# A change to a kernel

A Trainium2 kernel in raw Bass. Each change is traced through the code before it is run; then its result is given, and at the end why.

## The inputs

From the reference program:

~~~python
D_MODEL = 2048
BATCH = 1
SEQ = 256
DEPTH = 2
MEM_TOKENS = 256
EPS = 1e-6
ROPE_THETA = 10000.0
Q_BLOCK = 128
MLA_HEADS = D_MODEL // 256
QK_NOPE_DIM = 128
QK_ROPE_DIM = 64
QK_HEAD_DIM = QK_NOPE_DIM + QK_ROPE_DIM
V_HEAD_DIM = 128
Q_LORA_RANK = D_MODEL // 4
KV_LORA_RANK = D_MODEL // 8
MLA_WIDTH = MLA_HEADS * V_HEAD_DIM
CONV_WIDTH = D_MODEL // 4
CONV_K = 3
MEM_HEADS = 4
MEM_HEAD_DIM = D_MODEL // 16
MEM_WIDTH = MEM_HEADS * MEM_HEAD_DIM
MIX_WIDTH = MLA_WIDTH + CONV_WIDTH + MEM_WIDTH
IN_SPLITS = (Q_LORA_RANK, KV_LORA_RANK, QK_ROPE_DIM, CONV_WIDTH, CONV_WIDTH, CONV_WIDTH, MEM_WIDTH, MIX_WIDTH)
IN_COLS = Q_LORA_RANK + KV_LORA_RANK + QK_ROPE_DIM + 3 * CONV_WIDTH + MEM_WIDTH + MIX_WIDTH
DEPTH_2 = 1
GRID_W = 64
CTX_LEN = 256
N_MIXERS = 3
N_MOD = 6
MLP_HIDDEN = 4 * D_MODEL
NORM_EPS = 1e-6
FNET_GROUPS = 8
FNET_GROUP_DIM = D_MODEL // FNET_GROUPS
HGRN_EXPAND = 128
HGRN_HEADS = D_MODEL // HGRN_EXPAND
HGRN_DK = HGRN_EXPAND
HGRN_CHUNK = 16
def setup_inputs(seed=0):
    out = dict(first_inputs(seed))
    for name, value in second_inputs(seed + 1).items():
        if name != "x":
            out[name + "_2"] = value
    return out
def setup_inputs(seed=0):
    import zlib
    import numpy as np
    out = dict(_drawn_inputs(seed))
    spreads = {}
    factors = {'q_norm_g': 8.0, 'kv_norm_g': 8.0, 'mem_norm_g': 8.0, 'b_mod_2': 6.4, 'norm_g_2': 4.31}
    for name, (base, spread) in spreads.items():
        noise = np.random.default_rng([zlib.crc32(name.encode()), seed]).standard_normal(out[name].shape)
        drawn = base * np.exp(spread * noise) if base else spread * noise
        out[name] = __import__('jax').numpy.asarray(drawn.astype(out[name].dtype))
    for name, factor in factors.items():
        out[name] = (out[name] * factor).astype(out[name].dtype)
    return out
~~~

## The kernel

This version passes the check below. Parts that the changes do not touch are left out, as marked.

~~~python
from contextlib import ExitStack
import concourse.bass as bass
from concourse import mybir
F32 = mybir.dt.float32
F32R = mybir.dt.float32r
I32 = mybir.dt.int32
BF16 = mybir.dt.bfloat16
ALU = mybir.AluOpType
ACT = mybir.ActivationFunctionType
AX_X = mybir.AxisListType.X
P = 128
D = 2048
SEQ = 256
MT = SEQ // P
KT = D // P
DEPTH = 2
HEADS, NOPE, ROPE, VD = 8, 128, 64, 128
QHEAD = NOPE + ROPE
QL, KVL = 512, 256
QLT, KVT = QL // P, KVL // P
CW = 512
CT = CW // P
MH = 4
EPS = 1e-6
NMOD = 6
MODCOLS = NMOD * D
C_Q = 0
C_KV = C_Q + QL
C_GB = C_KV + KVL + ROPE
C_GC = C_GB + CW
C_XIN = C_GC + CW
C_QM = C_XIN + CW
C_GATE = C_QM + MH * P
UNITW = 2048
RAW = 4
HIR = 4
CREDIT = 8
AHEAD = 3
LO_POOL = 4
GROUPS = (
    [("mem", "MEM", 512, 8, 4), ("qlat", "FM", 512, 4, 4), ("kvlat", "FM", 384, 4, 4),
     ("gc", "FM", 512, 4, 4)]
    + [("uq", "UQ", 384, 1, 4)] * 4 + [("ukv", "UKV", 512, 1, 2)] * 4
    + [("xin", "FM", 512, 4, 4), ("gb", "FM", 512, 4, 4), ("qmem", "FM", 512, 4, 4)]
    + [("gate", "FM", 512, 4, 4)] * 4 + [("wo", "TM", 512, 4, 4)] * 4
)
NG = len(GROUPS)
UNIT_AT = [sum(g[3] for g in GROUPS[:i]) for i in range(NG + 1)]
LU = UNIT_AT[-1]
LH = 2 * LU
H_AT = [2 * u for u in UNIT_AT]
G_OF = {name: i for i, name in reversed(list(enumerate(g[0] for g in GROUPS)))}
assert LU % RAW == 0 and LH % HIR == 0 and NG % 2 == 1
def acc_of(g):
    return (g + 1) % 2
def group_of(s):
    return max(g for g in range(NG) if H_AT[g] <= s)
ACT_READS = [0, 0] + [g for g in range(1, NG) if GROUPS[g][0] not in ("xin", "gb")]
DVE_READS = [g for g in range(NG) if GROUPS[g][0] in ("uq", "xin", "gb", "gate", "wo")]
ACC_CREDIT = 2
MK_END = H_AT[1] - 2
READS_ACT, READS_DVE = len(ACT_READS), len(DVE_READS)
MCH = MODCOLS // 512 // DEPTH
MU = MCH * KT // 2
MRING = 3
MOD_LEAD = 4
def mod_unit(s):
    return MOD_AT.index(s) if s in MOD_AT else None
GATE_PART = (2, 0, 1, 3)
QK_AT = [59 + 3 * h for h in range(HEADS)] + [84 + 3 * h for h in range(MH)]
NH = HEADS + MH
PT_LAG, PV_LAG = 4, 6
SUM_LAG, ROT_LAG, ROW_LAG, HI_LAG = 2, 4, 7, 8
C_CONV = 2 * KT + QLT + KVT
G_CONST = C_CONV + 3 * CT + 10
X_AT = 0
X_T_AT = 9
LAT_AT = (H_AT[G_OF["gc"] - 1], H_AT[G_OF["gc"]] + 1)
MOD_PAUSE = [*range(H_AT[G_OF["uq"]], H_AT[G_OF["xin"]] + 2), LAT_AT[1] + SUM_LAG, H_AT[G_OF["wo"] + 1] - 1, H_AT[G_OF["wo"] + 2] - 1,
             *(h + 1 for h in H_AT[G_OF["gate"] + 1:G_OF["gate"] + 5])]
MOD_AT = [s for s in range(H_AT[1], LH - 6) if s not in MOD_PAUSE][:MU]
assert len(MOD_AT) == MU
M3_BUSY = [q + PV_LAG for q in QK_AT] + [LAT_AT[1] + ROW_LAG]
MOD_T_AT = [min(t for t in range(MOD_AT[8 * c + 7] + 6, LH) if t - 1 not in M3_BUSY and t not in M3_BUSY) for c in range(MCH)]
MEM_AT = {f: 4 * (f // 4 - 1) + f % 4 // 2 for f in range(4, KT)}
MEM_HEAD = {f: LH - 10 + 2 * f for f in range(4)}
ENDED = {H_AT[g + 1]: g for g in range(NG)}
PI = 3.1415925
INV_TURN = 0.15915494309189535
ROUNDER = 12582912.0
TURN_PARTS = (6.28125, 0.001934051513671875, 1.255422830581665e-06, 2.430840251310684e-10)
def half_of(s):
    g = GROUPS[group_of(s)]
    return g[2] * g[4] // 2
def build_program(nc, x, memt, positions, small, w_in, w_uq, w_ukv, w_mk, w_mv, w_o, post_g,
                  consts, rope_c, dft, cvec, bmod, ng2, w_mod, w_fnet, w_mlp_in, w_mlp_out, out):
    scratch = nc.dram_tensor("mod_rows", [2 * KT, P], F32).ap()
    ctx = ExitStack()
    with ctx:
        origin = nc.sbuf_base + (-nc.sbuf_base) % 64
        def at(name, shape, kb, dt=F32):
            return nc.alloc_sbuf_tensor_at(name, shape, dt, offset=origin + int(kb * 1024))
        def sem(name):
            return ctx.enter_context(nc.semaphore(name))
# ... lines 105 to 111 left out
        X = at("X", [P, MT, D], 112)
        A = 128
# ... lines 114 to 119 left out
        U = at("U", [P, CT, SEQ + 2], A + 6)
# ... lines 121 to 123 left out
        O = at("O", [P, KT, SEQ], A + 12)
# ... lines 125 to 127 left out
        V = at("V", [P, MT, HEADS * VD], A + 41)
# ... lines 129 to 148 left out
        AB = at("AB", [P, KT, SEQ], 32)
# ... lines 150 to 165 left out
        R = at("R", [P, 2 * KT], m + 1.4375)
# ... lines 167 to 172 left out
        SS, MS, RS = 0, 4, 8
        LS, LM, LR = 12, 16, 20
        NM, RSUM, RINV = 24, 28, 32
        PS = 36
        OS, OM, OR = 44, 46, 48
        POW, EPSC, MX = 50, 52, 54
        modS = at("modS", [P, 4 * MCH], m + 2.25)
        assert origin + (m + 2.4375) * 1024 <= nc.sbuf_top
        acc = [ctx.enter_context(nc.psum_tensor(f"acc{i}", [P, 1024], F32)) for i in range(2)]
        M = [ctx.enter_context(nc.psum_tensor(f"M{i}", [P, 512], F32)) for i in range(4)]
        MODCOL = 480
        raw_in = [sem(f"raw_in{i}") for i in range(RAW)]
        hi_ready, lo_ready = sem("hi_ready"), sem("lo_ready")
        half_used = sem("half_used")
        acc_act, acc_dve = sem("acc_act"), sem("acc_dve")
        ident_in, x_in, small_in, post_in = map(sem, ("ident_in", "x_in", "small_in", "post_in"))
        mem_in = [sem(f"mem_in{i}") for i in range(4)]
        memr_in = [sem(f"memr_in{i}") for i in range(2)]
        vec_in, rope_in, c_in, dft_in = map(sem, ("vec_in", "rope_in", "c_in", "dft_in"))
        ones_set, pow_set = sem("ones_set"), sem("pow_set")
        rope_step, ang_ready, sin_ready, c_exp = map(sem, ("rope_step", "ang_ready", "sin_ready", "c_exp"))
        lo_pool = sem("lo_pool")
        sq_step, pool_step = sem("sq_step"), sem("pool_step")
        mem_sq, mem_add, mem_sum, mem_ss, mem_rstd, mem_rot, mem_T, mem_row, mem_xn, mem_hi, mem_lo = map(sem, (
            "mem_sq", "mem_add", "mem_sum", "mem_ss", "mem_rstd", "mem_rot", "mem_T", "mem_row", "mem_xn", "mem_hi", "mem_lo"))
        x_ss, x_rstd, x_xn, x_T, x_hi, x_lo = map(sem, ("x_ss", "x_rstd", "x_xn", "x_T", "x_hi", "x_lo"))
        residual_done = sem("residual_done")
        LN = ("raw", "sq", "sum", "ss", "rstd", "rot", "row", "val", "hi", "lo")
        lat = [{n: sem(f"{w}_{n}") for n in LN} for w in ("q", "kv")]
        swap_in, rope_prod, rope_out, conv_step = map(sem, ("swap_in", "rope_prod", "rope_out", "conv_step"))
        S_ready, mx_ready, nm_ready, exp_ready, inv_ready, P_ready, PT_done, PT_out, PV_done, o_out = map(sem, (
            "S_ready", "mx_ready", "nm_ready", "exp_ready", "inv_ready", "P_ready", "PT_done", "PT_out", "PV_done", "o_out"))
        g_tanh, y_val, y_hi, y_lo = map(sem, ("g_tanh", "y_val", "y_hi", "y_lo"))
        row_sq, o_ss, o_rstd, x_new, zero_set = map(sem, ("row_sq", "o_ss", "o_rstd", "x_new", "zero_set"))
        mod_in = [sem(f"mod_in{i}") for i in range(MRING)]
        mod_used, mod_step, mod_T, mod_out, mod_done = map(sem, ("mod_used", "mod_step", "mod_T", "mod_out", "mod_done"))
        r_ready, r_T, rows_ready, rows_out = map(sem, ("r_ready", "r_T", "rows_ready", "rows_out"))
        row_in = [sem(f"row_in{i}") for i in range(2)]
        csx_ready, ab_ps, ab_out, ab_val, f_ps, f_pq, f_mix, f_hi, f_lo = map(sem, (
            "csx_ready", "ab_ps", "ab_out", "ab_val", "f_ps", "f_pq", "f_mix", "f_hi", "f_lo"))
        x2_T, x2_rot, x2_row, x2_rowed, x2_val, x2_shifted, x2_hi, x2_lo, x2_lo_pool = map(sem, ("x2_T", "x2_rot", "x2_row", "x2_rowed", "x2_val", "x2_shifted", "x2_hi", "x2_lo", "x2_lo_pool"))
        m_rel, m_sq, m_hi, m_lo = map(sem, ("m_rel", "m_sq", "m_hi", "m_lo"))
        fin_step = sem("fin_step")
        stored = sem("stored")
        FN_H, ML_H = DEPTH * LH, DEPTH * LH + 32
        LO0 = DEPTH * (LH - LH // LO_POOL)
        ACT0 = DEPTH * READS_ACT + ACC_CREDIT
        DVE0 = DEPTH * READS_DVE + ACC_CREDIT
        DVE1 = DVE0 + 4
        def load_unit(sp, base, u, dst, src):
            sp.wait_ge(half_used, base + 2 * (u - RAW) + 2 + CREDIT)
            sp.dma_start(dst, src).then_inc(raw_in[u % RAW], 16)
        def weight_rows(w, k0, nk, c0, n):
            return w[k0 * P:(k0 + nk) * P, c0:c0 + n].rearrange("(k p) n -> p k n", p=P)
        def slot(u, nk, n):
            return raw[u % RAW][:, 0:nk * n].rearrange("p (k n) -> p k n", k=nk)
        def split_hi(act, base, s, n):
            u = s // 2
            act.wait_ge(raw_in[u % RAW], 2 * base + 16 * (u // RAW + 1))
            act.wait_ge(half_used, base + s - HIR + 1 + CREDIT)
            nc.scalar.activation(whi[s % HIR][:, 0:n], raw[u % RAW][:, (s % 2) * n:(s % 2) * n + n],
                                 ACT.Copy).then_inc(hi_ready, 1)
        def split_lo(engine, unit, base, s, n, done):
            u = s // 2
            engine.wait_ge(hi_ready, base + s + 1)
            part = slice((s % 2) * n, (s % 2) * n + n)
            unit.tensor_tensor(wlo[u % RAW][:, part], raw[u % RAW][:, part],
                               whi[s % HIR][:, 0:n].bitcast(F32), ALU.subtract).then_inc(done, 1)
        def of_pool(s):
            return s % LO_POOL == LO_POOL - 1
        def mm(o, a, b, start, stop):
            return nc.tensor.matmul(o, a, b, start=start, stop=stop, skip_group_check=True)
        def halves(s, width, nk):
            n = nk * width
            hi = whi[s % HIR][:, 0:n].rearrange("p (k n) -> p k n", n=width)
            lo = wlo[s // 2 % RAW][:, (s % 2) * n:(s % 2) * n + n].rearrange("p (k n) -> p k n", n=width)
            return hi, lo
        def fm_half(s, ps, act_in, cols, k0, nk, first, last, width):
            hi, lo = halves(s, width, nk)
            ah, al = act_in
            for kk in range(nk):
                k = k0 + kk
                for t, col in enumerate(cols):
                    o = ps[:, t * SEQ:(t + 1) * SEQ]
                    mm(o, col(hi[:, kk, :]), ah[:, k, :], first and kk == 0 and t % 2 == 0, False)
                    mm(o, col(hi[:, kk, :]), al[:, k, :], False, False)
                    w = mm(o, col(lo[:, kk, :]), ah[:, k, :], False, last and kk == nk - 1)
            return w
        def tm_half(s, ps, act_in, k0, nk, first, last, width):
            hi, lo = halves(s, width, nk)
            ah, al = act_in
            for kk in range(nk):
                k = k0 + kk
                for t in range(MT):
                    o = ps[:, t * width:(t + 1) * width]
                    tok = slice(t * P, (t + 1) * P)
                    mm(o, ah[:, k, tok], hi[:, kk, :], first and kk == 0, False)
                    mm(o, ah[:, k, tok], lo[:, kk, :], False, False)
                    w = mm(o, al[:, k, tok], hi[:, kk, :], False, last and kk == nk - 1)
            return w
        def ukv_half(s, ps, k, first, last):
            hi, lo = halves(s, 512, 1)
            fm_half(s, ps, (kvh, kvl), [lambda w: w[:, 0:NOPE], lambda w: w[:, 256:256 + NOPE]], k, 1, first, last, 512)
            def vcols(w):
                return w[:, 0, :].rearrange("p (h c) -> p h c", h=2)[:, :, NOPE:NOPE + VD]
            for t in range(MT):
                o = ps[:, 512 + t * SEQ:512 + (t + 1) * SEQ].rearrange("p (h c) -> p h c", h=2)
                tok = slice(t * P, (t + 1) * P)
                mm(o, kvh[:, k, tok], vcols(hi), first and t == 0, False)
                mm(o, kvh[:, k, tok], vcols(lo), False, False)
                w = mm(o, kvl[:, k, tok], vcols(hi), False, last)
            return w
        four = [lambda w, t=t: w[:, t * P:(t + 1) * P] for t in range(4)]
        def bank(g):
            return acc[g // 2][:, g % 2 * 512:(g % 2 + 1) * 512] if g < 4 else M[g - 4][:, :]
        block = ctx.enter_context(nc.Block())
        @block.sync
        def _(sp):
# ... lines 291 to 293 left out
            with sp.Fori(0, DEPTH) as l:
                def load_mem(b):
                    sp.dma_start(memr[:, b % 2, :, :], memt[4 * b:4 * b + 4].rearrange("k p n -> p k n")).then_inc(memr_in[b % 2], 16)
                def of_layer(w):
                    return w[bass.ds(l, 1)].rearrange("a k n -> (a k) n")
                w_mod_l = w_mod.rearrange("k (l n) -> l k n", l=DEPTH)[bass.ds(l, 1)].rearrange("a k n -> (a k) n")
                def load_mods(u):
                    for s in (2 * u - MOD_LEAD, 2 * u - MOD_LEAD + 1):
                        j = mod_unit(s)
                        if j is not None:
                            sp.wait_ge(mod_used, l * MU + j + 1)
                            sp.dma_start(modw[j % MRING][:, :].rearrange("p (k n) -> p k n", k=2),
                                         weight_rows(w_mod_l, 2 * (j % 8), 2, 512 * (j // 8), 512)).then_inc(mod_in[j % MRING], 16)
# ... lines 307 to 311 left out
                for g, (name, kind, width, units, nk) in enumerate(GROUPS):
                    w, c0 = src[name]
                    for i in range(units):
                        u = UNIT_AT[g] + i
                        if kind == "MEM":
                            load_unit(sp, l * LH, u, slot(u, nk, width), weight_rows(mem_w[i % 2], i // 2 * nk, nk, 0, width))
                            for b in (2, 3):
                                if u == 2 * b - 2:
# ... lines 320 to 323 left out
                        if name == "gate":
                            c0 = C_GATE + (GATE_PART[g - G_OF[name]] - (g - G_OF[name])) * width
                        load_unit(sp, l * LH, u, slot(u, nk, width),
                                  weight_rows(w, i * nk, nk, c0 + (g - G_OF[name]) * width, width))
                        load_mods(u)
# ... lines 329 to 352 left out
            with sp.Fori(0, 4) as q:
                w1 = w_mlp_in.rearrange("k (q n) -> q k n", q=4)[bass.ds(q, 1)].rearrange("a k n -> (a k) n")
                w2 = w_mlp_out.rearrange("(q k) n -> q k n", q=4)[bass.ds(q, 1)].rearrange("a k n -> (a k) n")
                for n in range(8):
                    for i in range(4):
                        u = 4 * n + i
                        load_unit(sp, ML_H + 64 * q, u, slot(u, 4, 512),
                                  weight_rows(w1 if n < 4 else w2, 4 * i, 4, 512 * (n % 4), 512))
            for i in range(2 * MT):
                sp.wait_ge(x_new, 2 * DEPTH + 4 + i + 1)
                t, c = i // 2, slice(i % 2 * (D // 2), (i % 2 + 1) * (D // 2))
                sp.dma_start(out[t * P:(t + 1) * P, c], X[:, t, c]).then_inc(stored, 16)
            sp.wait_ge(stored, 32 * MT)
        @block.gpsimd
        def _(pool):
            nc.gpsimd.memset(ones[:, :], 1.0).then_inc(ones_set, 1)
            nc.gpsimd.memset(sc[:, POW:POW + 2], -0.5).then_inc(pow_set, 1)
            nc.gpsimd.memset(sc[:, EPSC:EPSC + 2], EPS).then_inc(pow_set, 1)
            nc.gpsimd.memset(otok[:, :, :], 0.0).then_inc(zero_set, 1)
            pool.wait_ge(pow_set, 2)
            def rstd(s0, m0, r0, step, done, n=2):
                nc.gpsimd.tensor_tensor(sc[:, m0:m0 + n], sc[:, s0:s0 + n], sc[:, EPSC:EPSC + n], ALU.add).then_inc(pool_step, 1)
                pool.wait_ge(pool_step, step)
                nc.gpsimd.tensor_tensor(sc[:, r0:r0 + n], sc[:, m0:m0 + n], sc[:, POW:POW + n], ALU.pow).then_inc(done, 1)
            pool.wait_ge(mem_ss, 1)
            rstd(SS, MS, RS, 1, mem_rstd)
            pool.wait_ge(mem_row, 1)
            for f in range(8):
                nc.gpsimd.tensor_tensor(memr[:, f // 4, f % 4, :], memx[:, f, :], mrow[:, :], ALU.mult).then_inc(mem_xn, 1)
            with pool.Fori(0, DEPTH) as l:
                def norm_mem(b, n):
                    pool.wait_ge(memr_in[b % 2], 32 * l + 16 * n)
                    for i in range(4):
                        own = memr[:, b % 2, i, :]
                        nc.gpsimd.tensor_tensor(own, own, mrow[:, :], ALU.mult).then_inc(mem_xn, 1)
                for s in range(LH):
                    if s == 0:
                        pool.wait_ge(o_ss, l + 1)
                        rstd(OS, OM, OR, l * 4 + 2, o_rstd)
                    if of_pool(s + AHEAD):
                        split_lo(pool, nc.gpsimd, l * LH, s + AHEAD, half_of(s + AHEAD), lo_pool)
                    if s == 0:
                        norm_mem(2, 1)
                    if s == X_AT + 3:
                        pool.wait_ge(x_ss, l + 1)
                        rstd(SS + 2, MS + 2, RS + 2, l * 4 + 3, x_rstd)
                    if s == 4:
                        norm_mem(3, 1)
                    for i in range(2):
                        if s == LAT_AT[i] + SUM_LAG + 1:
                            pool.wait_ge(lat[i]["ss"], l + 1)
                            rstd(LS + 2 * i, LM + 2 * i, LR + 2 * i, l * 4 + 4 + i, lat[i]["rstd"])
                    if s == MEM_HEAD[0] - 4:
                        norm_mem(0, 2)
                        norm_mem(1, 2)
            n = DEPTH * 4 + 1
            pool.wait_ge(o_ss, DEPTH + 1)
            rstd(OS, OM, OR, n + 1, o_rstd)
            for t in range(MT):
                pool.wait_ge(sq_step, 2 * DEPTH + t + 2)
                rstd(SS + 2 + t, MS + 2 + t, RS + 2 + t, n + 2 + t, x_rstd, 1)
            pool.wait_ge(o_ss, DEPTH + 2)
            rstd(OS, OM, OR, n + 4, o_rstd)
            pool.wait_ge(x_ss, DEPTH + 2)
            rstd(SS + 2, MS + 2, RS + 2, n + 5, x_rstd)
            for f in range(1, KT, 2):
                pool.wait_ge(x2_hi, f + 1)
                nc.gpsimd.tensor_tensor(Hlo[:, f, :], vtmp[:, f % 4, :], Hhi[:, f, :].bitcast(F32), ALU.subtract).then_inc(x2_lo_pool, 1)
            pool.wait_ge(x_new, 2 * DEPTH + 4)
            nc.gpsimd.memset(otok[:, :, :], 0.0).then_inc(zero_set, 1)
            pool.wait_ge(o_ss, DEPTH + 3)
            rstd(OS, OM, OR, n + 6, o_rstd)
        @block.scalar
        def _(act):
            def squares(src, c, at_step, done, ready=None, ready_at=0):
                for t in range(MT):
                    act.wait_ge(sq_step, at_step + t + 1)
                    if ready is not None:
                        act.wait_ge(ready, ready_at + t + 1)
                    w = nc.scalar.activation(junk[:, :], src[:, t, :], ACT.Square, scale=D ** -0.5, accum_out=sc[:, c + t:c + t + 1])
                    w.then_inc(sq_step, 1)
                act.wait_ge(sq_step, at_step + MT + 1)
                act.sem_inc(done, 1)
            def flat(ap):
                return ap.rearrange("p h n -> p (h n)")
            def row_squares(tiles, n):
                for t in range(MT):
                    q = junk[:, t * 512 + 1024 * (n % 2):(t + 1) * 512 + 1024 * (n % 2)]
                    w = nc.scalar.activation(q, tiles[t], ACT.Square, scale=D ** -0.5,
                                             accum_out=sc[:, PS + 4 * t + n:PS + 4 * t + n + 1])
                    w.then_inc(row_sq, 1)
            def round_mem(base, of_layer, f):
                act.wait_ge(mem_xn, of_layer + f + 1)
                if f >= 8:
                    act.wait_ge(half_used, base + 4 * (f // 4 - 2) + 3 + f % 4 // 2 + CREDIT)
                nc.scalar.activation(memh[:, f % 8, :], memr[:, f // 4 % 2, f % 4, :], ACT.Copy,
                                     scale=gs[:, KT + f:KT + f + 1]).then_inc(mem_hi, 1)
# ... lines 450 to 461 left out
            act.sem_inc(acc_act, ACC_CREDIT)
            for s in range(AHEAD):
                split_hi(act, 0, s, 1024)
            act.wait_ge(mem_T, 1)
# ... lines 466 to 474 left out
            with act.Fori(0, DEPTH) as l:
                base = l * LH
                for s in range(LH + 1):
                    if s < LH:
                        split_hi(act, base, s + AHEAD, half_of((s + AHEAD) % LH))
                    if s in MOD_T_AT:
                        c = MOD_T_AT.index(s)
# ... lines 482 to 485 left out
                    for h in range(NH):
                        b = h % 2
                        if s == QK_AT[h]:
                            act.wait_ge(nm_ready, l * NH + h + 1)
                            scale = float(QHEAD if h < HEADS else P) ** -0.5
                            for t in range(MT):
                                w = nc.scalar.activation(prob[:, b, t, :], M[b][:, t * SEQ:(t + 1) * SEQ], ACT.Exp, scale=scale,
# ... lines 493 to 498 left out
                        if s == QK_AT[h] + PV_LAG:
                            act.wait_ge(PV_done, l * NH + h + 1)
                            nc.scalar.activation(O[:, h if h < HEADS else h + CT, :], M[3][:, 0:SEQ], ACT.Copy).then_inc(o_out, 1)
                    for f in MEM_AT:
                        if s == MEM_AT[f]:
# ... lines 504 to 515 left out
                    for w, nt in ((0, QLT), (1, KVT)):
                        if s == LAT_AT[w] + HI_LAG:
                            act.wait_ge(lat[w]["val"], l + 1)
                            o, i = (qlh, 0) if w == 0 else (kvh, QLT)
                            nc.scalar.activation(flat(o[:, :, :]), flat(rawlat[:, i:i + nt, :]), ACT.Copy).then_inc(lat[w]["hi"], 1)
                    g = ENDED.get(s)
                    name = GROUPS[g][0] if g is not None else None
                    if name is not None:
                        a = acc[acc_of(g)]
                        i = g - G_OF[name]
# ... lines 526 to 563 left out
                        nc.scalar.activation(flat(gate[:, :, :]), a[:, :], ACT.Tanh, scale=0.5).then_inc(g_tanh, 1)
                        act.wait_ge(g_tanh, l * 4 + i + 1)
                        act.sem_inc(acc_act, 1)
                    if name == "wo":
                        row_squares([a[:, t * 512:(t + 1) * 512] for t in range(MT)], i)
                        act.wait_ge(row_sq, 2 * (4 * l + i) + 2)
                        act.sem_inc(acc_act, 1)
                    for i in range(4):
                        if s == H_AT[G_OF["gate"] + i + 1] + 2:
                            act.wait_ge(y_val, l * 4 + i + 1)
                            part = GATE_PART[i]
                            nc.scalar.activation(Yhi[:, 4 * part:4 * part + 4, :], gate[:, :, :], ACT.Copy).then_inc(y_hi, 1)
                    for h in range(NH):
                        b = h % 2
                        if s == QK_AT[h] + 1:
                            act.wait_ge(inv_ready, l * NH + h + 1)
                            for t in range(MT):
                                w = nc.scalar.activation(prob[:, b, t, :], prob[:, b, t, :], ACT.Copy,
                                                         scale=sc[:, RINV + 2 * b + t:RINV + 2 * b + t + 1])
                            w.then_inc(P_ready, 1)
            act.wait_ge(r_T, 1)
            nc.scalar.activation(rows[:, :], M[0][0:2 * KT, 0:P], ACT.Copy).then_inc(rows_ready, 1)
            squares(X, SS + 2, DEPTH * 2, x_ss, x_new, DEPTH * 2)
            for g in range(KT // 2):
                act.wait_ge(ab_ps, g + 1)
                for f in (2 * g, 2 * g + 1):
                    w = nc.scalar.activation(AB[:, f, :], bank(g)[:, f % 2 * SEQ:(f % 2 + 1) * SEQ], ACT.Copy, scale=A1[:, f:f + 1])
                w.then_inc(ab_out, 1)
            for g in range(KT // 2 + 2):
                if g < KT // 2:
                    act.wait_ge(f_ps, g + 1)
                    if g >= 2:
                        act.wait_ge(f_mix, g - 1)
                    nc.scalar.activation(flat(pq[:, g % 2, :, :]), bank(g), ACT.Copy).then_inc(f_pq, 1)
                if g >= 2:
                    act.wait_ge(f_mix, g - 1)
                    nc.scalar.activation(Hhi[:, 2 * g - 4:2 * g - 2, :], mix[:, g % 2, :, :], ACT.Copy).then_inc(f_hi, 1)
            for s in range(33):
                if s < 32:
                    split_hi(act, FN_H, s + AHEAD, 1024)
                if s and s % 8 == 0:
                    act.wait_ge(half_used, FN_H + s + CREDIT)
                    row_squares([acc[(s // 8 - 1) % 2][:, t * 512:(t + 1) * 512] for t in range(MT)], s // 8 - 1)
# ... lines 607 to 611 left out
            for f in range(KT):
                act.wait_ge(x2_val, f + 1)
                shift = modT[:, 3 * KT + f:3 * KT + f + 1]
                if f % 2 == 0:
                    nc.scalar.activation(Hhi[:, f, :], vtmp[:, f % 4, :], ACT.Identity, bias=shift).then_inc(x2_hi, 1)
                else:
                    nc.scalar.activation(vtmp[:, f % 4, :], vtmp[:, f % 4, :], ACT.Identity, bias=shift).then_inc(x2_shifted, 1)
                    act.wait_ge(x2_shifted, f // 2 + 1)
                    nc.scalar.activation(Hhi[:, f, :], vtmp[:, f % 4, :], ACT.Copy).then_inc(x2_hi, 1)
            def mlp_round(q, ahead):
                base = ML_H + 64 * q
                for s in range(64):
                    if s + AHEAD < ahead:
                        split_hi(act, base, s + AHEAD, 1024)
                    if ahead == 64 and s in (41, 49, 57):
                        whole_squares(s // 8 - 5)
                    if s in (8, 16, 24, 32):
# ... lines 629 to 633 left out
            def whole_squares(j):
                act.wait_ge(acc_dve, DVE1 + 12 + j + 1)
                row_squares([otok[:, t, j * 512:(j + 1) * 512] for t in range(MT)], j)
            with act.Fori(0, 3) as q:
                mlp_round(q, 64 + AHEAD)
            mlp_round(3, 64)
            whole_squares(3)
        @block.vector
        def _(dve):
            def flat(ap):
                return ap.rearrange("p h n -> p (h n)")
            def tt(o, a, b, op):
                return nc.vector.tensor_tensor(o, a, b, op)
            def step(ins, n):
                ins.then_inc(rope_step, 1)
                dve.wait_ge(rope_step, n)
# ... lines 650 to 664 left out
            for i, half in ((3, 2), (4, 1)):
                dve.wait_ge(mem_add, i)
                tt(flat(msq[:, 0:half, :]), flat(msq[:, 0:half, :]), flat(msq[:, half:2 * half, :]), ALU.add).then_inc(mem_add, 1)
            split_lo(dve, nc.vector, 0, 0, 1024, lo_ready)
            dve.wait_ge(mem_sum, 1)
            nc.vector.tensor_scalar(sc[:, SS:SS + 2], M[0][:, 0:2], 1.0 / D, None, ALU.mult).then_inc(mem_ss, 1)
            split_lo(dve, nc.vector, 0, 1, 1024, lo_ready)
            dve.wait_ge(mem_rstd, 1)
            dve.wait_ge(ident_in, 16)
# ... lines 674 to 677 left out
            dve.sem_inc(acc_dve, ACC_CREDIT)
            split_lo(dve, nc.vector, 0, 2, 1024, lo_ready)
            def residual(src, n):
                for t in range(MT):
                    nc.vector.scalar_tensor_tensor(X[:, t, :], src[t], sc[:, OR + t:OR + t + 1], X[:, t, :],
                                                   ALU.mult, ALU.add).then_inc(x_new, 1)
                for t in range(MT):
                    dve.wait_ge(x_new, 2 * n + t + 1)
                    dve.sem_inc(residual_done, 1)
            rows_of = [otok[:, t, :] for t in range(MT)]
            def scaled_rows(a, gain, n, squared):
                for t in range(MT):
                    dve.wait_ge(row_sq, squared + t + 1)
                    w = tt(otok[:, t, n * 512:(n + 1) * 512], a[:, t * 512:(t + 1) * 512], gain[:, n * 512:(n + 1) * 512], ALU.mult)
                return w
            def row_sums():
                return nc.vector.tensor_reduce(sc[:, OS:OS + 2], sc[:, PS:PS + 8].rearrange("p (t n) -> p t n", t=MT), AX_X, ALU.add)
            def mem_rest(of_layer, f):
                dve.wait_ge(mem_hi, of_layer + f + 1)
                nc.vector.scalar_tensor_tensor(meml[:, f % 8, :], memr[:, f // 4 % 2, f % 4, :], gs[:, KT + f:KT + f + 1],
                                               memh[:, f % 8, :].bitcast(F32), ALU.mult, ALU.subtract).then_inc(mem_lo, 1)
            for f in range(4):
                mem_rest(0, f)
            dve.wait_ge(sin_ready, 2)
            nc.vector.tensor_scalar(sinT[:, :], swap[:, :], ropev[:, 1:2], None, ALU.mult)
            step(tt(cosT[:, :], kpe[:, :], kpe[:, :], ALU.mult), n + 1)
            step(nc.vector.tensor_scalar(cosT[:, :], cosT[:, :], -2.0, 1.0, ALU.mult, ALU.add), n + 2)
            dve.wait_ge(c_exp, 1)
            step(nc.vector.tensor_scalar(cv[:, KT:2 * KT], cv[:, KT:2 * KT], 1.0, None, ALU.add), n + 3)
            step(nc.vector.reciprocal(cv[:, 2 * KT:], cv[:, KT:2 * KT]), n + 4)
            step(tt(cv[:, 2 * KT:], cv[:, 2 * KT:], cv[:, 0:KT], ALU.mult), n + 5)
            nc.vector.memset(sc[:, PS:PS + 8], 0.0).then_inc(zero_set, 1)
            dve.wait_ge(zero_set, 2)
            dve.wait_ge(vec_in, 32)
            dve.wait_ge(x_in, 16)
            with dve.Fori(0, DEPTH) as l:
                base = l * LH
                dve.wait_ge(acc_act, l * READS_ACT + ACC_CREDIT)
                row_sums().then_inc(o_ss, 1)
                for s in range(LH + 1):
                    if s < LH and not of_pool(s + AHEAD):
                        split_lo(dve, nc.vector, base, s + AHEAD, half_of((s + AHEAD) % LH), lo_ready)
                    for h in range(NH):
                        b = h % 2
                        n = l * NH + h + 1
                        if s == QK_AT[h]:
                            dve.wait_ge(S_ready, n)
                            nc.vector.tensor_reduce(sc[:, MX + 2 * b:MX + 2 * b + 2], M[b][:, :].rearrange("p (t n) -> p t n", t=MT),
                                                    AX_X, ALU.max).then_inc(mx_ready, 1)
                            dve.wait_ge(mx_ready, n)
                            nc.vector.tensor_scalar(sc[:, NM + 2 * b:NM + 2 * b + 2], sc[:, MX + 2 * b:MX + 2 * b + 2],
                                                    -float(QHEAD if h < HEADS else P) ** -0.5, None, ALU.mult).then_inc(nm_ready, 1)
                        if s == QK_AT[h] + 1:
                            dve.wait_ge(exp_ready, n)
                            nc.vector.reciprocal(sc[:, RINV + 2 * b:RINV + 2 * b + 2], sc[:, RSUM + 2 * b:RSUM + 2 * b + 2]).then_inc(inv_ready, 1)
                    if s == X_AT:
                        dve.wait_ge(o_rstd, l + 1)
                        dve.wait_ge(acc_dve, l * READS_DVE + ACC_CREDIT)
                        residual(rows_of, l)
                    for f in MEM_AT:
                        if s == MEM_AT[f]:
                            mem_rest(l * KT, f)
# ... lines 740 to 755 left out
                    j = mod_unit(s)
                    if j is not None:
                        c = j // 8
                        dve.wait_ge(mod_in[j % MRING], MU // MRING * 16 * l + 16 * (j // MRING + 1))
                        if j % 8 == 0 and c >= 2:
                            dve.wait_ge(mod_T, l * MCH + c - 1)
                        for kk in range(2):
# ... lines 763 to 766 left out
                            if k == 0:
                                w = nc.vector.tensor_scalar(a, part, co, None, ALU.mult)
                            else:
                                dve.wait_ge(mod_step, l * 2 * MU + 2 * j + kk)
                                w = nc.vector.scalar_tensor_tensor(a, part, co, a, ALU.mult, ALU.add)
# ... lines 772 to 800 left out
                    g = ENDED.get(s)
                    name = GROUPS[g][0] if g is not None else None
                    if name is not None:
                        a = acc[acc_of(g)]
                        i = g - G_OF[name]
                        if g in DVE_READS:
                            dve.wait_ge(half_used, base + s + CREDIT)
                    if name in ("kvlat", "uq"):
                        n = 0 if name == "kvlat" else i + 1
                        dve.wait_ge(swap_in, 5 * l + n + 1)
                        if name == "kvlat":
                            o = kpe[:, :]
                            tt(o, o, cosT[:, :], ALU.mult)
                        else:
                            o = qpe[:, i, :]
                            tt(o, a[:, 512:768], cosT[:, :], ALU.mult).then_inc(acc_dve, 1)
# ... lines 817 to 865 left out
            def mod(i):
                return modT[:, i * KT:(i + 1) * KT]
            def ng(i):
                return ngs[:, i * KT:(i + 1) * KT]
# ... lines 870 to 898 left out
            for s in range(33):
                if s < 32:
                    split_lo(dve, nc.vector, FN_H, s + AHEAD, 1024, lo_ready)
                if s and s % 8 == 0:
                    i = s // 8 - 1
                    if i == 0:
# ... lines 905 to 915 left out
            def x2_rest(f):
                dve.wait_ge(x2_hi, f + 1)
                nc.vector.scalar_tensor_tensor(Hlo[:, f, :], vtmp[:, f % 4, :], modT[:, 3 * KT + f:3 * KT + f + 1],
                                               Hhi[:, f, :].bitcast(F32), ALU.add, ALU.subtract).then_inc(x2_lo, 1)
            for f in range(KT):
                if f in (0, KT - 2):
                    dve.wait_ge(x2_T, 1 if f == 0 else 2)
                if f >= 4:
                    dve.wait_ge(x2_lo_pool if f % 2 else x2_lo, f // 2 - 1)
                nc.vector.scalar_tensor_tensor(vtmp[:, f % 4, :], bank(f // 2)[:, f % 2 * SEQ:(f % 2 + 1) * SEQ], A2[:, f:f + 1],
                                               mrow[:, :], ALU.mult, ALU.mult).then_inc(x2_val, 1)
                if f % 2:
                    x2_rest(f - 1)
            def mlp_round(q, ahead):
                base = ML_H + 64 * q
                for s in range(65):
                    if s < 64 and s + AHEAD < ahead:
                        split_lo(dve, nc.vector, base, s + AHEAD, 1024, lo_ready)
                    if ahead == 64 and s in (42, 50, 58):
                        final_gain(s // 8 - 5)
                    if s in (8, 16, 24, 32):
# ... lines 937 to 950 left out
            def final_gain(j):
                if j == 0:
                    dve.wait_ge(row_in[1], 16)
                dve.wait_ge(acc_dve, DVE1 + 12 + j + 1)
                for t in range(MT):
                    c = slice(j * 512, (j + 1) * 512)
                    w = tt(fin[:, t, c], otok[:, t, c], rowb[1][:, c], ALU.mult)
                w.then_inc(fin_step, 1)
            with dve.Fori(0, 3) as q:
                mlp_round(q, 64 + AHEAD)
            mlp_round(3, 64)
            final_gain(3)
# ... lines 963 to 969 left out
                                                   ALU.mult, ALU.add).then_inc(x_new, 1)
        @block.tensor
        def _(pe):
            pe.sem_inc(half_used, CREDIT)
            pe.wait_ge(ident_in, 16)
            pe.wait_ge(ones_set, 1)
            pe.wait_ge(mem_add, 5)
            for t in range(MT):
                i = mm(M[0][:, t:t + 1], msq[:, 0, t * P:(t + 1) * P], ones[:, 0:1], True, True)
            i.then_inc(mem_sum, 1)
            pe.wait_ge(mem_rot, 1)
            for t in range(MT):
                i = nc.tensor.transpose(M[1][:, t * P:(t + 1) * P], rot[:, t, :], ident[:, :])
            i.then_inc(mem_T, 1)
            with pe.Fori(0, DEPTH) as l:
                base = l * LH
                def mod_sums_read(s):
                    c = sum(t <= s for t in MOD_T_AT)
                    if c:
                        pe.wait_ge(mod_out, l * MCH + c)
                def wait_lo(s):
                    if of_pool(s):
                        pe.wait_ge(lo_pool, l * (LH // LO_POOL) + s // LO_POOL + 1)
                    else:
                        pe.wait_ge(lo_ready, l * (LH - LH // LO_POOL) + s + 1 - (s + 1) // LO_POOL)
                for s in range(LH + 1):
                    if X_T_AT <= s < X_T_AT + KT // 2:
                        if s == X_T_AT:
                            pe.wait_ge(x_xn, 2 * l + 2)
                            pe.wait_ge(mem_row, 1)
                        for f in (2 * (s - X_T_AT), 2 * (s - X_T_AT) + 1):
                            if f >= 4:
                                pe.wait_ge(x_lo, l * KT + f - 3)
                            for t in range(MT):
                                i = nc.tensor.transpose(M[f % 4][:, t * P:(t + 1) * P], xn[:, t, f * P:(f + 1) * P], ident[:, :])
                            i.then_inc(x_T, 1)
                    for w, nt in ((0, QLT), (1, KVT)):
                        s0 = LAT_AT[w]
                        if s == s0 + SUM_LAG:
                            pe.wait_ge(lat[w]["sq"], l + 1)
                            for t in range(MT):
                                for k in range(nt):
                                    i = mm(M[2 * w][:, t:t + 1], sqlat[:, QLT * w + k, t * P:(t + 1) * P], ones[:, 0:1], k == 0, k == nt - 1)
                            i.then_inc(lat[w]["sum"], 1)
                        if s == s0 + ROW_LAG:
                            pe.wait_ge(lat[w]["rot"], l + 1)
# ... lines 1016 to 1019 left out
                    for h in range(NH):
# ... lines 1021 to 1023 left out
                        if s == QK_AT[h] + PV_LAG:
# ... lines 1025 to 1028 left out
                            for kt in range(MT):
                                v = V[:, kt, h * VD:(h + 1) * VD] if h < HEADS else mv[:, kt, mem_head * P:(mem_head + 1) * P]
                                i = mm(M[3][:, 0:SEQ], v, probT[:, kt, :], kt == 0, kt == MT - 1)
                            i.then_inc(PV_done, 1)
# ... lines 1033 to 1044 left out
                    for h in range(NH):
# ... lines 1046 to 1048 left out
                        if s == QK_AT[h]:
# ... lines 1050 to 1057 left out
                            for t in range(MT):
                                tok = slice(t * P, (t + 1) * P)
                                o = M[b][:, t * SEQ:(t + 1) * SEQ]
                                if h < HEADS:
                                    pb = 64 * (h % 2)
                                    mm(o, O[:, h, tok], kn[:, h, :], True, False)
                                    i = mm(o, qpe[pb:pb + 64, h // 2, tok], kpe[pb:pb + 64, :], False, True)
                                else:
                                    i = mm(o, O[:, h + CT, tok], mkT[:, mem_head, :], True, True)
                            i.then_inc(S_ready, 1)
                    if s + 1 in MOD_T_AT:
# ... lines 1069 to 1079 left out
                        i.then_inc(mod_T, 1)
                    if s == LH:
                        continue
                    g = group_of(s)
# ... lines 1084 to 1099 left out
                    if first:
                        pe.wait_ge(acc_act, l * READS_ACT + (g if g < 3 else sum(r <= g - 2 for r in ACT_READS)) + ACC_CREDIT)
                        if g - 2 in DVE_READS:
                            pe.wait_ge(acc_dve, l * READS_DVE + sum(r <= g - 2 for r in DVE_READS) + ACC_CREDIT)
# ... lines 1104 to 1147 left out
            for s in range(32):
# ... lines 1149 to 1155 left out
                pe.wait_ge(f_lo, min(s + 1, KT // 2))
                pe.wait_ge(lo_ready, LO0 + s + 1)
                tm_half(s, acc[n % 2], (Hhi, Hlo), 2 * (s % 8), 2, s % 8 == 0, s % 8 == 7, 512).then_inc(half_used, 1)
            def x2_tile(f, t):
                return nc.tensor.transpose(bank(f // 2)[:, f % 2 * SEQ + t * P:f % 2 * SEQ + (t + 1) * P],
                                           X[:, t, f * P:(f + 1) * P], ident[:, :])
# ... lines 1162 to 1174 left out
            with pe.Fori(0, 4) as q:
                base = ML_H + 64 * q
                for s in range(64):
# ... lines 1178 to 1188 left out
                    if n == 4:
                        pe.wait_ge(m_lo, 4 * q + (s - 32) // 2 + 1)
                    pe.wait_ge(lo_ready, LO0 + 32 + 64 * q + s + 1)
                    k0 = 2 * (s % 8)
                    if n < 4:
# ... lines 1194 to 1197 left out
def kernel(**inputs):
# ... lines 1199 to 1202 left out
    def fm(v):
        return np.ascontiguousarray(np.moveaxis(v.reshape(*v.shape[:-1], -1, P), -1, -2))
# ... lines 1205 to 1210 left out
    sign = np.tile(np.repeat(np.array([-1.0, 1.0], np.float32), half), 2)
    rope_c = np.stack([np.tile(freq, P // half), sign], axis=1).astype(np.float32)
# ... lines 1213 to 1228 left out
    aps = {k: nc.dram_tensor(f"in_{k}", v.shape, mybir.dt.from_np(v.dtype), kind="ExternalInput").ap() for k, v in arrays.items()}
    out = nc.dram_tensor("out_0", [SEQ, D], F32, kind="ExternalOutput").ap()
# ... lines 1231 to 1234 left out
~~~

## The check

Each version is built for the chip and then run in the instruction-level simulator with its race detector on. The run must end, and the outputs must be finite and agree with the reference within bounds. A version can fail by a data race, a semaphore race, a deadlock, NaN or inf, wrong values, a read of memory that it has not written, or a refusal by the build. The simulator fills memory that was never written with NaN and refuses most reads of bytes that still belong to an earlier tile.

## Change 1, to the kernel above

~~~diff
--- before.py
+++ after.py
@@ -36,7 +36,6 @@
 HIR = 4
 CREDIT = 8
 AHEAD = 3
-LO_POOL = 4
 GROUPS = (
     [("mem", "MEM", 512, 8, 4), ("qlat", "FM", 512, 4, 4), ("kvlat", "FM", 384, 4, 4),
      ("gc", "FM", 512, 4, 4)]
@@ -191,7 +190,6 @@
         vec_in, rope_in, c_in, dft_in = map(sem, ("vec_in", "rope_in", "c_in", "dft_in"))
         ones_set, pow_set = sem("ones_set"), sem("pow_set")
         rope_step, ang_ready, sin_ready, c_exp = map(sem, ("rope_step", "ang_ready", "sin_ready", "c_exp"))
-        lo_pool = sem("lo_pool")
         sq_step, pool_step = sem("sq_step"), sem("pool_step")
         mem_sq, mem_add, mem_sum, mem_ss, mem_rstd, mem_rot, mem_T, mem_row, mem_xn, mem_hi, mem_lo = map(sem, (
             "mem_sq", "mem_add", "mem_sum", "mem_ss", "mem_rstd", "mem_rot", "mem_T", "mem_row", "mem_xn", "mem_hi", "mem_lo"))
@@ -215,7 +213,7 @@
         fin_step = sem("fin_step")
         stored = sem("stored")
         FN_H, ML_H = DEPTH * LH, DEPTH * LH + 32
-        LO0 = DEPTH * (LH - LH // LO_POOL)
+        LO0 = DEPTH * LH
         ACT0 = DEPTH * READS_ACT + ACC_CREDIT
         DVE0 = DEPTH * READS_DVE + ACC_CREDIT
         DVE1 = DVE0 + 4
@@ -238,8 +236,6 @@
             part = slice((s % 2) * n, (s % 2) * n + n)
             unit.tensor_tensor(wlo[u % RAW][:, part], raw[u % RAW][:, part],
                                whi[s % HIR][:, 0:n].bitcast(F32), ALU.subtract).then_inc(done, 1)
-        def of_pool(s):
-            return s % LO_POOL == LO_POOL - 1
         def mm(o, a, b, start, stop):
             return nc.tensor.matmul(o, a, b, start=start, stop=stop, skip_group_check=True)
         def halves(s, width, nk):
@@ -389,8 +385,6 @@
                     if s == 0:
                         pool.wait_ge(o_ss, l + 1)
                         rstd(OS, OM, OR, l * 4 + 2, o_rstd)
-                    if of_pool(s + AHEAD):
-                        split_lo(pool, nc.gpsimd, l * LH, s + AHEAD, half_of(s + AHEAD), lo_pool)
                     if s == 0:
                         norm_mem(2, 1)
                     if s == X_AT + 3:
@@ -582,6 +576,7 @@
                                                          scale=sc[:, RINV + 2 * b + t:RINV + 2 * b + t + 1])
                             w.then_inc(P_ready, 1)
             act.wait_ge(r_T, 1)
+            act.wait_ge(mem_xn, DEPTH * KT + 8)
             nc.scalar.activation(rows[:, :], M[0][0:2 * KT, 0:P], ACT.Copy).then_inc(rows_ready, 1)
             squares(X, SS + 2, DEPTH * 2, x_ss, x_new, DEPTH * 2)
             for g in range(KT // 2):
@@ -715,7 +710,7 @@
                 dve.wait_ge(acc_act, l * READS_ACT + ACC_CREDIT)
                 row_sums().then_inc(o_ss, 1)
                 for s in range(LH + 1):
-                    if s < LH and not of_pool(s + AHEAD):
+                    if s < LH:
                         split_lo(dve, nc.vector, base, s + AHEAD, half_of((s + AHEAD) % LH), lo_ready)
                     for h in range(NH):
                         b = h % 2
@@ -988,10 +983,7 @@
                     if c:
                         pe.wait_ge(mod_out, l * MCH + c)
                 def wait_lo(s):
-                    if of_pool(s):
-                        pe.wait_ge(lo_pool, l * (LH // LO_POOL) + s // LO_POOL + 1)
-                    else:
-                        pe.wait_ge(lo_ready, l * (LH - LH // LO_POOL) + s + 1 - (s + 1) // LO_POOL)
+                    pe.wait_ge(lo_ready, l * LH + s + 1)
                 for s in range(LH + 1):
                     if X_T_AT <= s < X_T_AT + KT // 2:
                         if s == X_T_AT:
~~~

### Trace

1. The hunks in order.
 - `LO_POOL`, the semaphore `lo_pool` and `of_pool` are removed.
 - `LO0` becomes `DEPTH * LH`.
 - The GpSimd block loses its `split_lo`, which wrote `wlo` and read `raw` and `whi`.
 - ScalarE gains `act.wait_ge(mem_xn, DEPTH * KT + 8)` before it writes `rows`.
 - VectorE now runs `split_lo` for every `s < LH`, incrementing `lo_ready`.
 - TensorE's `wait_lo` becomes one wait on `lo_ready`.

2. Sizes. Units are 8+4+4+4 = 20, plus 8 for uq and ukv, 12 for xin, gb and qmem, 16 for gate and 16 for wo. So `LU` is 72 and `LH` is 144. The remaining asserts still hold: 72 and 144 are divisible by 4, and NG is odd.

3. `lo_ready` counts. VectorE splits halves 0, 1, 2 before the loop, giving 3. Layer 0, step 0 splits half 3, giving 4. Step 70 splits half 73, giving 74. Step 143 splits half 146, giving 147 = 144 + 3. Layer 1 then starts at 147, and its step 0 gives 148. TensorE at layer l, half s waits for `l * LH + s + 1`: 1 for the first half, 145 for half 0 of layer 1, and 288 for its last half. The increments come in half order from one engine, so each value means that exactly this half and all earlier ones are written.

4. Counts after the loop. At exit `lo_ready` is 291 and `LO0` is 288. The next phase waits for `LO0 + s + 1`, from 289 to 320, and VectorE's `split_lo(dve, nc.vector, FN_H, s + AHEAD, ...)` supplies halves 3 to 34 there, ending at 323. The MLP waits for `LO0 + 32 + 64 * q + s + 1`, first 321, so the three ahead carry over. Part of `mlp_round` is left out; its printed `split_lo` condition and `ahead` values are unchanged.

5. Widths. The removed GpSimd call used `half_of(s + AHEAD)` without a modulus. VectorE uses `half_of((s + AHEAD) % LH)`. For halves 3, 7, ... 143 both give the same width. Halves 144 to 146 were already VectorE's and use group 0's 1024. Operands remain fp32-sized SBUF slices, legal on VectorE.

6. Could VectorE overwrite `wlo` while TensorE reads it? Half 11 writes the place of half 3 (`u` = 5, slot 1, second part). `split_lo` waits for `hi_ready >= base + 12`. ScalarE produced that only after `half_used >= base + 11 - 4 + 1 + CREDIT`, so halves 0 to 7 are finished, half 3 among them. The same chain covers every new half.

7. `whi` and `raw` reuse. ScalarE rewrites `whi[3]` for half 7 after half 3 was used. TensorE used half 3 only after `lo_ready` counted its split, so VectorE's read is complete. Reloading `raw` waits on `half_used` in `load_unit`, which carries the same proof.

8. Does the new VectorE wait close a cycle? At s divisible by 4 VectorE now begins by waiting for half s+3's high part. ScalarE issues that first in its own step s, after halves up to s-1. A cycle needs TensorE half s-1 or ScalarE step s-1 to require VectorE's step s. At s = 0, `residual` follows the split. ScalarE's `split_hi` of half 3 needs only the preamble or the previous layer's halves, neither of which takes that residual. That is free.

9. At s = 68, a QK step, VectorE waits for half 71's high part, then for `S_ready`. ScalarE issues that high part before its `nm_ready` wait in the same step. TensorE forms the scores at iteration 68 after half 67. No loop. At group ends, such as s = 80, VectorE additionally waits for `half_used >= base + s + CREDIT`, no later progress than the split needs. The latent and mod consumers are partly left out. The printed one at s = 32, ScalarE's `lat[0]["val"]`, comes after ScalarE's `split_hi` of half 35.

10. What did the removed GpSimd splits order besides `wlo`? At s = 130 GpSimd does `norm_mem(0, 2)` and `norm_mem(1, 2)`. Its later split of half 135 was then waited for by TensorE, so finishing the loop implied something about those writes to `memr`. In the last layer `MEM_HEAD` consumes f = 0 to 3 only; the next four belong to a layer that never comes. That leaves `memr[:, 1]` and the read of `mrow` without a printed in-loop consumer.

11. The added wait addresses this. `mem_xn` receives 8 before the loop and 16 per layer, so 40 in all, and `DEPTH * KT + 8` is 2·16 + 8 = 40. It is the full count, so every GpSimd multiplication is complete, across its cores too: the Trainium skill's GPSIMD Engine Reference says that instruction completion requires all eight cores. Every later ScalarE write follows, `AB` and `Hhi` among them, and what waits for ScalarE's `rows_ready` or `x_ss` follows as well.

12. Can that wait hang? It needs `memr_in[1]` at 32 + 32 = 64 in layer 1. The load is part of the same loop body in both layers, and GpSimd needs nothing after ScalarE's post-loop point to reach it. GpSimd's later `rstd` waits come after these multiplications in its order. It ends.

13. Could GpSimd, now freed from `hi_ready` pacing, run too early inside the loop? Each `norm_mem` waits for its own load, `32 * l + 16 * n`. Each `rstd` waits for `o_ss`, `x_ss` or the latent's `ss` at l + 1. `pool_step` keeps its order (2, 3, 4, 5, then 6 onward). Consumers of `memr` wait for `mem_xn`; ScalarE's `round_mem` does so explicitly. `OR` is rewritten only after VectorE's `o_ss`, issued after the previous `residual`, whose completion VectorE awaited through `x_new`.

14. Left out: the addresses of `memr`, `mrow` and `rows`, and the first VectorE and sync work after the loop. Whether another tensor there shares `memr[:, 1]` ahead of ScalarE's wait cannot be read; no printed line shows it.

15. Weighing. Counts agree at 1, 145, 288, 289 and 321, buffer reuse is carried by `hi_ready` and `half_used`, and no cycle appears. The riskiest place is `rows` and later tensors against GpSimd's last memory-row multiplications; `act.wait_ge(mem_xn, DEPTH * KT + 8)` closes it for ScalarE and everything behind it. The remaining doubt is a data race by an unseen post-loop writer. The forecast is that the version should pass.

Verdict before the run: it passes the check (chance of passing: 83 in 100).

### Result

The version passed the check. It also gave the right result on a Trainium2 chip.

## Why change 1 passed

A near version failed with a data race:

~~~text
RaceCondition: Single-core race (core 0)
WRITE(rows_75) without proper synchronization with prior op WRITE(memr_74) which is Pool instruction #66, but this WRITE is only synchronized with Pool instructions through #63.
Prior Instruction I-1901 :  PL TensorTensor out=[dt.float32@memr_74_set+1536:[[2048, 128], [1, 256]]] in=[dt.float32@memr_74_set+1536:[[2048, 128], [1, 256]], dt.float32@mrow_86_set:[[256, 128], [1, 256]]] op=AluOpType.mult  update:S[mem_xn]++1
Current Instruction I-3227 : ACT Activation wait:S[r_T]>=1 out=[dt.float32@rows_75_set:[[128, 32], [1, 128]]] in=[dt.float32@M0_set:[[512, 32], [1, 128]], 0, 1, 0] func=ActivationFunctionType.Copy  update:S[rows_ready]++1
~~~

From that version to this one:

~~~diff
--- before.py
+++ after.py
@@ -577,4 +577,5 @@
                             w.then_inc(P_ready, 1)
             act.wait_ge(r_T, 1)
+            act.wait_ge(mem_xn, DEPTH * KT + 8)
             nc.scalar.activation(rows[:, :], M[0][0:2 * KT, 0:P], ACT.Copy).then_inc(rows_ready, 1)
             squares(X, SS + 2, DEPTH * 2, x_ss, x_new, DEPTH * 2)
~~~

The easiest thing to break was an ordering that the removed splits gave as a side effect. In layer 1, `norm_mem(1, 2)` runs at s = 130, and no later layer consumes its four results. Before the change, GpSimd went on to split halves 135, 139 and 143, and TensorE waited for each through `lo_pool`. By the time `r_T` reached ScalarE, that wait also covered GpSimd's multiplications.

The change removes that chain. The near version's message shows what was left: ScalarE's write of `rows_75` was ordered only after Pool instruction #63, while #66 writes `memr_74` at element 1536. That offset is 1·1024 + 2·256, which is `memr[:, 1, 2, :]`, the third of the last four multiplications. The two names share bytes, by the message. `r_T` says nothing about those multiplications.

`act.wait_ge(mem_xn, DEPTH * KT + 8)` closes it. `mem_xn` gets 8 increments before the loop and 16 in each of two layers, so 40 is its final value, and every multiplication has completed. The rule comes from the message: a write to shared bytes must be synchronized with another engine's earlier write. The new single `lo_ready` count is exact as well: 147 after layer 0, 291 after layer 1, against `LO0` = 288 plus the three halves ahead.

The trace in hindsight. Steps 10 and 11 decided it: they found that the removed splits had ordered the last `memr` multiplications and that the added wait takes the full count of 40. One detail of step 9 is false: s = 80 ends the `qmem` group, which is not in `DVE_READS`, so the printed `half_used` wait is not taken there. It is taken at s = 72 (`gb`) and s = 88 (`gate`), and the step's conclusion of no loop does not depend on the example.

Step 12's claim that the load recurs in both layers, and step 14's doubt about the addresses, rested on left-out lines. The message settles part of step 14: `rows` does overlap `memr[:, 1]`. The pass shows that the race detector found no other unordered sharer; the right result on the chip does not prove this order by itself. The deadlock and buffer-reuse suspicions of steps 6 to 9 are also settled for the checker by the pass.

To carry over. When work is taken off an engine together with the semaphore that others waited on, look for that engine's earlier writes whose completion only this wait proved, especially last-trip writes that nothing consumes and whose bytes another tensor reuses.
